# A change to a kernel

A Trainium2 kernel in Tile for eight cores. Each change is traced through the code before it is run; then its result is given, and at the end why.

## The inputs

From the reference program:

~~~python
D_MODEL = 1024
BATCH = 1
SEQ = 512
DEPTH = 2
N_MIXERS = 2
N_SSD = (DEPTH + 1) // 2
N_GMLP = DEPTH // 2
SSD_EXPAND = 2
SSD_INNER = SSD_EXPAND * D_MODEL
SSD_HEADDIM = 64
SSD_HEADS = SSD_INNER // SSD_HEADDIM
SSD_GROUPS = 8
SSD_STATE = 128
SSD_CONV_DIM = SSD_INNER + 2 * SSD_GROUPS * SSD_STATE
SSD_IN_DIM = 2 * SSD_INNER + 2 * SSD_GROUPS * SSD_STATE + SSD_HEADS
CONV_K = 4
CHUNK = 128
DT_MIN = 0.001
DT_MAX = 0.1
GMLP_INNER = 2 * D_MODEL
GMLP_GROUPS = 16
GMLP_GROUP_DIM = GMLP_INNER // GMLP_GROUPS
GMLP_CHUNK = 128
FFN_DIM = int(math.ceil((8 * D_MODEL / 3) / 256) * 256)
PLE_DIM = 256
RMS_EPS = 1e-6
LN_EPS = 1e-5
kernel_name = 'hybrid_ssd_gmlp_trunk'
_first_inputs = setup_float32
_narrow_inputs = setup_float32
~~~

The reference program's inputs, by name, type and shape, before any split over the cores:

~~~text
x: bfloat16 [1, 512, 1024]
p: bfloat16 [2, 1, 512, 256]
norm_mix: bfloat16 [2, 1024]
norm_ffn: bfloat16 [2, 1024]
ssd_w_in: bfloat16 [1, 1024, 6176]
ssd_conv_w: bfloat16 [1, 4, 4096]
ssd_conv_b: bfloat16 [1, 4096]
ssd_dt_bias: bfloat16 [1, 32]
ssd_a_log: bfloat16 [1, 32]
ssd_d: bfloat16 [1, 32]
ssd_norm_w: bfloat16 [1, 2048]
ssd_w_out: bfloat16 [1, 2048, 1024]
gmlp_w_in: bfloat16 [1, 1024, 4096]
gmlp_b_in: bfloat16 [1, 4096]
gmlp_ln_w: bfloat16 [1, 2048]
gmlp_ln_b: bfloat16 [1, 2048]
gmlp_w_s: bfloat16 [1, 16, 128, 128]
gmlp_b_s: bfloat16 [1, 16, 128]
gmlp_w_out: bfloat16 [1, 2048, 1024]
ffn_w_gate: bfloat16 [2, 1024, 2816]
ffn_w_up: bfloat16 [2, 1024, 2816]
ffn_w_down: bfloat16 [2, 2816, 1024]
ple_w_proj: bfloat16 [2, 256, 1024]
ple_norm: bfloat16 [2, 1024]
ple_gate_norm: bfloat16 [2, 1024]
ple_w_gate: bfloat16 [2, 1024, 1024]
final_norm: bfloat16 [1024]
~~~

## The kernel

This version passes the check below. Parts that the changes do not touch are left out, as marked.

~~~python
from concourse import mybir
import concourse.bass as bass
BF = mybir.dt.bfloat16
HF = mybir.dt.float16
F32 = mybir.dt.float32
ALU = mybir.AluOpType
ACT = mybir.ActivationFunctionType
AX = mybir.AxisListType
G = [list(range(8))]
W8 = ("core_a", "core_b", "hbm")
NP = 2
BUFS = {"esq": 1, "ew": 1, "ot": 1, "rws": 1, "sqx": 1, "rwf": 1, "sg": 3, "g": 4, "gss": 4, "xd": 4, "wm": 4, "bt": 4, "xe": 3, "gs": 1, "cbm": 4, "gn": 4}
ROW_TILES = ("esq", "ew", "rws", "rwf", "a2s", "nsq", "nhw", "nrs", "hns")
SSD_TILES = ("sqx", "rh", "dtv", "dtn", "cbm", "wm", "xd", "xe", "bt", "sd", "g", "y1", "gs", "gss", "gn")
HOP = {"PE": 0.2, "DVE": 0.13, "ACT": 0.13, "POOL": 0.13}
class Steps:
    def __init__(self):
        self.free = {"PE": 0.3, "DVE": 0.3, "ACT": 0.3, "POOL": 1.3, "DMA": 1.2}
        self.writes, self.live, self.done = {}, [], {}
        self.end, self.cols, self.filler, self.cur = 0.0, {}, None, None
        self.slots, self.held = {"a": [0.0] * 4, "t": [0.0] * 2, "s": [0.0] * 2}, {}
    def pe_rate(self, t):
        k = int((t + 8.6) / 3.4133)
        if self.cols.get(k - 1, 0) < 3060:
            return 1200.0
        return 2400.0 if self.cols.get(k - 2, 0) < 3060 else 1950.0
    def span(self, ap):
        dims = ap.ap
        width = dims[0][0] or 1
        lo = ap.offset % width if isinstance(ap.offset, int) else 0
        return lo, lo + sum((n - 1) * st for st, n in dims[1:]) + 1
    def ready(self, ap):
        lo, hi = self.span(ap)
        w = self.writes.get(ap.name, {})
        if (lo, hi) in w:
            return w[lo, hi]
        return max((t for (a, b), t in w.items() if a < hi and b > lo), default=0.0)
    def note(self, eng, op, outs, ins):
        n = outs[0].free_size()
        t = max([self.free[eng]] + [self.ready(a) for a in ins])
        if eng == "PE":
            n = ins[-1].free_size() if op == "matmul" else n
            if str(ins[0].dtype).endswith("32"):
                n *= 4
            dur = max(n / self.pe_rate(t), 0.026)
            k = int((t + 8.6) / 3.4133)
            self.cols[k] = self.cols.get(k, 0) + n
        elif eng == "DVE":
            half = all("16" in str(a.dtype) and not a.name.startswith("p") for a in outs + ins)
            dur = 0.07 + n * (0.00026 if op == "tensor_copy" and half else 0.00105)
        elif eng == "ACT":
            dur = 0.15 + n * 0.0007 + (0.1 if len(outs) > 1 else 0)
        else:
            dur = 0.51 + 0.15 * (n - 1) if outs[0].ap[0][1] <= 128 and n <= 2 else 0.14 + n * 0.0017
        self.free[eng] = t + dur
        done = t + dur + HOP[eng]
        self.end = max(self.end, done)
        for o in outs:
            self.writes.setdefault(o.name, {})[self.span(o)] = done
        if eng != "PE":
            for a in ins:
                tag = self.held.pop(a.name, None)
                if tag:
                    self.slots[tag].append(done)
    def alloc(self, tag, name):
        if self.slots[tag]:
            self.slots[tag].remove(min(self.slots[tag]))
        self.held[name] = tag
    def move(self, dst, src, nbytes, rate, lat, after=0.0):
        t = max(self.free["DMA"], after)
        if src is not None:
            t = max(t, self.ready(src) + 0.35)
            self.free["POOL"] = max(self.free["POOL"], self.ready(src)) + 0.1
        self.free["DMA"] = t + nbytes / rate
        self.end = max(self.end, self.free["DMA"] + lat)
        self.writes.setdefault(dst.name, {})[self.span(dst)] = self.free["DMA"] + lat
    def add(self, gen, prio, eng="PE", ready=0.0):
        self.live.append([gen, prio, ready, eng, None])
    def spawn(self, gen, eng, prio=0.5):
        self.add(gen, prio, eng, self.end)
    def fire(self, name, at=None):
        self.done[name] = self.end if at is None else at
    def start(self, th):
        t = max(th[2], self.free[th[3] if th[3] in self.free else "PE"])
        if th[3] not in self.free:
            for tag in th[3][2:]:
                t = max(t, min(self.slots[tag], default=1e9))
        return t
    def run(self):
        while self.live:
            for th in self.live:
                if th[4] is not None and th[4] in self.done:
                    th[2], th[4] = max(th[2], self.done[th[4]]), None
            cands = sorted(((self.start(th), th[1], i) for i, th in enumerate(self.live) if th[4] is None))
            s, _, i = cands[0]
            eng = self.live[i][3][:2]
            same = [(p, t, i) for t, p, i in cands if t <= s + 0.02 and self.live[i][3][:2] == eng]
            th = self.live[min(same)[2]]
            if eng == "PE" and self.filler is not None:
                while self.free["PE"] < s - 0.35:
                    self.filler()
            self.end, self.cur = s, th
            try:
                r = next(th[0])
            except StopIteration:
                self.live.remove(th)
                continue
            if isinstance(r, str):
                th[2], th[3] = self.end, r
            elif isinstance(r[1], str):
                th[2], th[3], th[4] = self.end, r[0], r[1]
            else:
                th[2], th[3] = s + r[1], r[0]
class Engine:
    def __init__(self, steps, real, eng):
        self.steps, self.real, self.eng, self.last = steps, real, eng, None
    def __getattr__(self, op):
        f = getattr(self.real, op)
        def call(*a, **k):
            r = f(*a, **k)
            self.last = r
            if op in ("dma_start", "partition_id", "preload_act_table", "preload_act_table_set", "memset", "affine_select"):
                return r
            aps = [x for x in list(a) + [v for n, v in k.items() if n not in ("out", "accum_out")] if hasattr(x, "free_size")]
            outs = [k[n] for n in ("out", "accum_out") if n in k]
            if "out" not in k:
                outs, aps = [aps[0]] + outs, aps[1:]
            self.steps.note(self.eng, op, outs, aps)
            return r
# ... lines 130 to 146 left out
def kernel(tc, ins, outs):
    nc = tc.nc
    E = Steps()
    V, S, P, T = (Engine(E, r, e) for r, e in ((nc.vector, "DVE"), (nc.scalar, "ACT"), (nc.gpsimd, "POOL"), (nc.tensor, "PE")))
    out = outs[0]
    def dep(later, earlier):
        tc.add_manual_dep(
            later.ins,
            earlier.ins.name,
            mybir.DependencyInfo(mybir.DependencyClass.Sync, mybir.DependencyReason.DATA),
            reason="issue order",
        )
# ... lines 159 to 162 left out
    ):
# ... lines 164 to 167 left out
        class wk:
            @staticmethod
            def tile(shape, dt, name):
                return (tmp0 if name in SSD_TILES else common if name in ROW_TILES else late_cm[1]).tile(shape, dt, name=name, bufs=BUFS.get(name, 2))
        early_cm = tc.sbuf_pool(name="early", bufs=1)
        ep = early_cm.__enter__()
        def ct(shape, dt=BF, name=None):
            return pools[-1].tile(shape, dt, name=name)
        def et(shape, dt=BF, name=None):
            return ep.tile(shape, dt, name=name)
        def pt(shape, dt=F32, tag="a", name="pa"):
            t = ps.tile(shape, dt, tag=tag, name=name, bufs={"a": 4, "t": 2, "s": 2}[tag])
            E.alloc(tag, t[:].name)
            return t
        xr = et([128, 4, 1024], name="xr")
        xin = ins["x"][0].rearrange("(j p) d -> p j d", p=128)
        r2 = lambda a: a.rearrange("l (k c) -> (l k) c", c=128)
        onesf = ct([128, 128], name="onesf")
        V.memset(onesf[:], 1.0)
# ... lines 187 to 190 left out
        def D(out, in_):
            r = nc.sync.dma_start(out=out, in_=in_)
            n = out.partition_size() * out.free_size() * 2
            run = in_.ap[-1][1] * 2
            E.move(out, None, n, 335e3 if run >= 512 else 180e3, 0.9, E.free["PE"] if E.live else 0.0)
            return r
        vr0 = ct([8, 128], name="vr0")
# ... lines 198 to 207 left out
        pid = nc.sync.partition_id()
# ... lines 209 to 246 left out
        V.memset(mhalf[:], -0.5)
        def rsqrt(dst, src):
            p, n = src.shape
            P.tensor_tensor(dst, src, mhalf[0:p, 0:n], ALU.pow)
        wg, wu, wd, wpg, wpp = [], [], [], [], []
        def load_ffn(l):
            g = ct([128, 8, 352], name=f"wg{l}")
            d1 = nc.sync.dma_start(out=g[:], in_=ins["ffn_w_gate"][l].rearrange("(k p) c -> p k c", p=128))
            u = ct([128, 8, 352], name=f"wu{l}")
            nc.sync.dma_start(out=u[:], in_=ins["ffn_w_up"][l].rearrange("(k p) c -> p k c", p=128))
            d = ct([128, 3, 1024], name=f"wd{l}")
            nc.sync.dma_start(out=d[:, 0:2, :], in_=ins["ffn_w_down"][l][0:256, :].rearrange("(k p) c -> p k c", p=128))
            nc.sync.dma_start(out=d[0:96, 2, :], in_=ins["ffn_w_down"][l][256:352, :])
            wg.append(g), wu.append(u), wd.append(d)
        def load_ple(l):
            pp = ct([128, 2, 1024], name=f"wpp{l}")
            nc.sync.dma_start(out=pp[:], in_=ins["ple_w_proj"][l].rearrange("(k p) c -> p k c", p=128))
            pg = ct([128, 8, 1024], name=f"wpg{l}")
            for q in range(2):
                nc.sync.dma_start(out=pg[:, 4 * q : 4 * q + 4, :], in_=ins["ple_w_gate"][l].rearrange("(k p) c -> p k c", p=128)[:, 4 * q : 4 * q + 4, :])
            wpp.append(pp), wpg.append(pg)
# ... lines 268 to 280 left out
        for q in range(NP):
            for s in range(4):
                if s < 2:
                    a2a_d[s, q] = ct([128, 8, 256], HF if s == 0 else BF, name=f"a2a{s}_{q}")
                    ag_d[s, q] = ct([128, 8, 8, 32], HF, name=f"ag{s}_{q}")
                    shared += [a2a_d[s, q][:], ag_d[s, q][:]]
                else:
                    a2a_d[s, q], ag_d[s, q] = a2a_d[1, q], ag_d[s - 2, q]
            st_d[q] = ct([128, 8, 12], F32, name=f"st{q}")
            shared.append(st_d[q][:])
            for j in range(2):
                fin_d[q, j] = ag_d[0, q][:].rearrange("p r o t -> p (r o t)").bitcast(BF)[:, 1024 * j : 1024 * j + 1024]
        with tc.collective(replica_groups=G, shared_outs=shared, sems=11 * NP) as cc:
            sems = list(cc.sems)
            def send(dst, src, **kw):
                sem = sems.pop(0)
                n = dst.partition_size() * dst.free_size() * (4 if str(dst.dtype).endswith("32") else 2)
                E.move(dst, src, n, 360e3, 0.45)
                inc = cc.remote_dma_broadcast_einops(dst, src, remote_sem=sem, **kw)
                cc.wait_inc(sem, inc, acquire=[dst])
            pwm = pt([128, 256], F32, "s", "pss")
            for i in range(13):
                T.matmul(pwm[:], onesf[:], warm[:], start=True, stop=True)
            E.slots[E.held.pop(pwm[:].name)].append(E.free["PE"])
            def start_fillers(tag):
                pw = pt([128, 256], F32, tag, "pss" if tag == "s" else "pt")
                def filler():
                    T.matmul(pw[:], onesf[:], warm[:], start=True, stop=True)
                E.filler = filler
            identf = ct([128, 128], F32, name="identf")
            V.tensor_copy(identf[:], ident[:])
            identh = ct([128, 128], HF, name="identh")
            V.tensor_copy(identh[:], ident[:])
            nm0 = ct([128, 8], F32, name="nm0")
            pv = pt([128, 8], BF, "t", "pt")
            T.transpose(pv[:], vr0[:], ident[0:8, 0:8])
            V.tensor_copy(nm0[:], pv[:])
# ... lines 318 to 323 left out
            nfin = vec[:, 56:64]
            def vecs(dst, src):
                n = dst.shape[1]
                pv = pt([128, n], BF, "t", "pt")
                T.transpose(pv[:], src[:], ident[0:n, 0:n])
                S.copy(dst[:], pv[:])
            hnT = et([128, 8, 512], HF, name="hnT")
            pre = et([128, 4, 515], HF, name="pre")
            V.memset(pre[:, :, 0:3], 0.0)
            rsb = et([128, 512], F32, name="rsb")
            ssx = ct([128, 4], F32, name="ssx")
            rsx = ct([128, 4], F32, name="rsx")
            def x_stats(q):
                for j in (2 * q, 2 * q + 1):
                    sqx = wk.tile([128, 1024], BF, name="sqx")
                    S.activation(sqx[:], xr[:, j, :], ACT.Square, accum_out=ssx[:, j : j + 1])
            def x_half(q, ks):
                for k2 in ks:
                    px = pt([128, 2, 256], BF, "t", "pt")
                    for kk in range(2):
                        k = 2 * k2 + kk
                        for jj in range(2):
                            T.transpose(px[:, kk, 128 * jj : 128 * jj + 128], xr[:, 2 * q + jj, 128 * k : 128 * k + 128], ident[:])
                    for kk in range(2):
                        k = 2 * k2 + kk
                        V.tensor_scalar(hnT[:, k, 256 * q : 256 * q + 256], px[:, kk, :], nmix[0][:, k : k + 1], None, ALU.mult)
            def x_rs(q):
                sl = slice(2 * q, 2 * q + 2)
                V.tensor_scalar(rsx[:, sl], ssx[:, sl], 1.0 / 1024, 1e-6, ALU.mult, ALU.add)
                rsqrt(rsx[:, sl], rsx[:, sl])
            def x_rsb(q):
                pb = pt([128, 256], F32, "s", "pss")
                for jj in range(2):
                    T.matmul(pb[:, 128 * jj : 128 * jj + 128], rsx[:, 2 * q + jj : 2 * q + jj + 1].to_broadcast((128, 128)), identf[:], start=True, stop=True)
                S.copy(rsb[:, 256 * q : 256 * q + 256], pb[:])
            dg = et([128, 4, 4, 128], HF, name="dg")
            dD = et([128, 2, 128], HF, name="dD")
            aneg = ct([128, 4], F32, name="aneg")
            def conv_setup():
# ... lines 363 to 381 left out
            def decay_dt():
# ... lines 383 to 386 left out
                v = wk.tile([128, 4, 4], F32, name="dtv")
                na = wk.tile([128, 4, 4], F32, name="dtn")
# ... lines 389 to 394 left out
            def decay_da(v, na):
                V.scalar_tensor_tensor(dt[:], v[:], 0.0, na[:], ALU.max, ALU.add)
                V.tensor_tensor(dab[:], dt[:], bc4(aneg[:]), ALU.mult)
                pm = pt([128, 4, 12], F32, "s", "pss")
                for j in range(4):
                    for i, mt in enumerate((tri, stri, onesf)):
                        T.matmul(pm[:, j, 4 * i : 4 * i + 4], mt[:], dab[:, j, :], start=True, stop=True)
                S.activation(sm[:], pm[:], ACT.Exp)
            def decay_rh(j):
                rh = wk.tile([128, 4, 128], BF, name="rh")
                V.tensor_tensor(
                    rh[:],
                    tri[:].unsqueeze(1).to_broadcast((128, 4, 128)),
                    dab[:, j, :].unsqueeze(2).to_broadcast((128, 4, 128)),
                    ALU.mult,
                )
                return rh
            def decay_lm(j, rh):
                pl = pt([128, 512], F32, "s", "pss")
                T.matmul(pl[:], stri[:], rh[:], start=True, stop=True)
                S.activation(Lm[:, j, :], pl[:], ACT.Exp)
            def aneg_exp():
                S.activation(aneg[:], hv[:, 1, :], ACT.Exp)
            def aneg_neg():
                V.tensor_scalar(aneg[:], aneg[:], -1.0, None, ALU.mult)
# ... lines 420 to 440 left out
            def in_xbc(q, c):
                t0, N = 256 * q, 256
                w = (wx[:, :, 0:128], wx[:, :, 128:256], wb[:], wc[:])[c]
                pp = pt([128, N])
                for k in range(8):
                    T.matmul(pp[:], w[:, k, :], hnT[:, k, t0 : t0 + N], start=k == 0, stop=k == 7)
                return pp
            def pre_evac(q, c, pp):
                V.tensor_tensor(pre[:, c, 3 + 256 * q : 259 + 256 * q], pp[:], rsb[:, 256 * q : 256 * q + 256], ALU.mult)
# ... lines 450 to 454 left out
                def tail():
                    S.activation(xbc[:, c, t0 : t0 + N], pp[:], ACT.Silu, bias=vec1[:, 16 + c : 17 + c])
                    convs[q] += 1
                    if convs[q] == 4:
                        E.fire(f"conv{q}")
                    return
                    yield
                E.spawn(tail(), "ACT")
            convs = [0, 0]
            def in_z(j):
                pp = pt([128, 256])
                for k in range(8):
                    T.matmul(pp[:], hnT[:, k, 128 * j : 128 * j + 128], wz[:, k, :], start=k == 0, stop=k == 7)
                def tail():
                    S.activation(sz[:, j, :], pp[:], ACT.Silu, scale=rsx[:, j : j + 1])
                    E.fire(f"z{j}")
                    return
                    yield
                E.spawn(tail(), "ACT")
# ... lines 474 to 477 left out
            def state_chain():
                for j in range(3):
# ... lines 480 to 482 left out
                    if j == 0:
                        yield "ACT"
                        S.copy(st[:, 1, :], pst[:])
                    else:
                        yield "DVE"
                        V.tensor_tensor(st[:, j + 1, :], sd[:], pst[:], ALU.add)
                    E.fire(f"st{j + 1}")
                    if j < 2:
                        yield "POOL"
                        sd = wk.tile([128, 256], F32, name="sd")
                        P.tensor_tensor(h4(sd[:]), h4(st[:, j + 1, :]), hb(sm[:, j + 1, 8:12]), ALU.mult)
            def ssd_chunk(j):
                yield ("PEt", f"conv{j // 2}")
                cs = slice(128 * j, 128 * j + 128)
                B, C = xbc[:, 2, cs], xbc[:, 3, cs]
                ptk = pt([128, 640], HF, "t", "pt")
                pcb = ptk[:, 384:640].bitcast(F32)
                for c in range(3):
                    T.transpose(ptk[:, 128 * c : 128 * c + 128], xbc[:, c, cs], identh[:])
                T.matmul(pcb, B, C, start=True, stop=True)
                yield "ACT"
                bts[j] = bt = wk.tile([128, 128], BF, name="bt")
                S.copy(bt[:], ptk[:, 256:384])
                yield ("DVE", 0)
                xd = wk.tile([128, 256], BF, name="xd")
                V.tensor_tensor(h4(xd[:]), h4(ptk[:, 0:256]), hb(dt[:, j, :]), ALU.mult)
                cbm = wk.tile([128, 128], BF, name="cbm")
                V.tensor_tensor(cbm[:], pcb, tri[:], ALU.mult)
                yield ("POOL", 0.45)
                if j < 3:
                    xes[j] = xe = wk.tile([128, 256], BF, name="xe")
                    P.tensor_tensor(h4(xe[:]), h4(xd[:]), hb(sm[:, j, 4:8]), ALU.mult)
                    E.fire(f"xe{j}")
                yield ("DVE", 0.2)
                wm = wk.tile([128, 4, 128], BF, name="wm")
                V.tensor_tensor(wm[:], Lm[:, j, :].rearrange("p (h l) -> p h l", l=128), cbm[:].unsqueeze(1).to_broadcast((128, 4, 128)), ALU.mult)
                yield ("PEa", f"st{j}") if j else "PEa"
                py = pt([128, 2, 256])
                for m in range(2):
                    T.matmul(py[:, 0, 128 * m : 128 * m + 128], xbc[:, m, cs], dD[:, m, :], start=True, stop=False, skip_group_check=True)
                    for hh in (2 * m, 2 * m + 1):
                        T.matmul(py[:, 0, 64 * hh : 64 * hh + 64], wm[:, hh, :], xd[:, 64 * hh : 64 * hh + 64], start=False, stop=True, skip_group_check=True)
                if j > 0:
                    T.matmul(py[:, 1, :], C, st[:, j, :], start=True, stop=True, skip_group_check=True)
                yield ("DVE", f"z{j}")
                g = wk.tile([128, 256], F32, name="g")
                if j > 0:
                    y1 = wk.tile([128, 256], F32, name="y1")
                    V.tensor_tensor(h4(y1[:]), h4(py[:, 1, :]), hb(sm[:, j, 0:4]), ALU.mult)
                    V.tensor_tensor(y1[:], y1[:], py[:, 0, :], ALU.add)
                    V.tensor_tensor(g[:], y1[:], sz[:, j, :], ALU.mult)
                else:
                    V.tensor_tensor(g[:], py[:, 0, :], sz[:, j, :], ALU.mult)
                yield "ACT"
                gs = wk.tile([128, 256], BF, name="gs")
                ss = wk.tile([128, 1], F32, name="gss")
                S.activation(gs[:], g[:], ACT.Square, accum_out=ss[:])
                yield "DVE"
                V.tensor_scalar(ss[:], ss[:], 1.0 / 256, 1e-5, ALU.mult, ALU.add)
                yield "POOL"
                rsqrt(ss[:], ss[:])
                yield "DVE"
                gn = wk.tile([128, 256], HF, name="gn")
                V.tensor_scalar(gn[:], g[:], ss[:], None, ALU.mult)
                yield "PEt"
                pg = pt([128, 2, 128], HF, "t", "pt")
                for m in range(2):
                    T.transpose(pg[:, m, :], gn[:, 128 * m : 128 * m + 128], identh[:])
                yield "ACT"
                S.activation(yT[:, 0, cs], pg[:, 0, :], ACT.Copy, scale=vec1[:, 20:21])
                yield ("DVE", 0)
                V.tensor_scalar(yT[:, 1, cs], pg[:, 1, :], vec1[:, 21:22], None, ALU.mult)
                E.fire(f"y{j}")
            def partial_send(s, q, rows, movs, prio):
                src = wk.tile([128, 8, 8, 32], HF if s == 0 else BF, "a2s")
                left = [4]
                def evac(o2, pp):
                    dst = src[:, :, 2 * o2 : 2 * o2 + 2, :].rearrange("p s o t -> p o s t")
                    sv = pp[:].rearrange("p o (s t) -> p o s t", t=32)
                    if o2 % 2:
                        S.copy(dst, sv)
                    else:
                        V.tensor_copy(dst, sv)
                    left[0] -= 1
                    if not left[0]:
                        E.fire(f"a2s{s}{q}")
                    return
                    yield
                for o2 in range(4):
                    if o2:
                        yield ("PEa", 0)
                    pp = pt([128, 2, 256])
                    for oo in range(2):
                        o = 2 * o2 + oo
                        for i, (w, mv) in enumerate(zip(rows, movs)):
                            T.matmul(pp[:, oo, :], w[:, 128 * o : 128 * o + 128], mv, start=i == 0, stop=i == len(movs) - 1)
                    E.spawn(evac(o2, pp), "ACT" if o2 % 2 else "DVE")
                yield ("POOL", f"a2s{s}{q}")
                send(a2a_d[s, q][:], src[:].rearrange("p s o t -> p s (o t)"), rearrange="R p S f -> S p R f")
                E.cur[1] = prio
            def rows_of(q):
                return h[:, :, 32 * q : 32 * q + 32]
            def reduce_rows(s, q):
                yield "PEa"
                pp = pt([128, 8, 32])
                for r in range(8):
                    T.matmul(pp[:].rearrange("p o t -> p (o t)"), ident[:], a2a_d[s, q][:, r, :], start=r == 0, stop=r == 7)
                yield "DVE"
                hr = rows_of(q)
                V.tensor_tensor(hr, hr, pp[:], ALU.add)
            def square_rows(q):
                sq = wk.tile([128, 8, 32], BF, name="nsq")
                S.activation(sq[:], rows_of(q), ACT.Square)
                return sq
            def spread(rs, nt):
                pb = pt([128, nt], F32, "s", "pss")
                T.matmul(pb[:], rs[:].to_broadcast((nt, 128)), identf[0:nt, 0:nt], start=True, stop=True)
                return pb
            def norm_rs(nt, sq, up=1.0):
                yield "PEs"
                pn = pt([nt, 1], F32, "s", "pss")
                for o in range(8):
                    T.matmul(pn[:], sq[:, o, :], onesf[:, 0:1], start=o == 0, stop=o == 7)
                yield "DVE"
                rs = wk.tile([nt, 1], F32, name="nrs")
                V.tensor_scalar(rs[:], pn[:], 1.0 / 1024 / up**2, 1e-6 / up**2, ALU.mult, ALU.add)
                yield "POOL"
                rsqrt(rs[:], rs[:])
                return rs
            def norm_send(s, q, w):
                yield "ACT"
                sq = square_rows(q)
                yield ("DVE", 0)
                hr = rows_of(q)
                hw = wk.tile([128, 8, 32], F32, name="nhw")
                V.tensor_tensor(hw[:], hr, w.unsqueeze(2).to_broadcast((128, 8, 32)), ALU.mult)
                rs = yield from norm_rs(32, sq)
                yield "PEs"
                pb = spread(rs, 32)
                yield "DVE"
                hn = wk.tile([128, 8, 32], HF, name="hns")
                V.tensor_tensor(hn[:], hw[:], pb[:].unsqueeze(1).to_broadcast((128, 8, 32)), ALU.mult)
                yield "POOL"
                send(ag_d[s, q][:].rearrange("p r o t -> p r (o t)"), hn[:].rearrange("p o t -> p (o t)"), repeat="R p f -> S p R f")
                E.cur[1] = 2 + s + q / 10
            def ffn(l, s_in, s_out, q):
                d = ag_d[s_in, q]
                mid = wk.tile([128, 3, 256], BF, name="mid")
                def gate(t, M, pgu):
                    sg = wk.tile([128, 256], F32, name="sg")
                    S.activation(sg[:M, :], pgu[:M, 0, :], ACT.Silu)
                    yield ("DVE", f"up{l}{q}{t}")
                    V.tensor_tensor(mid[:M, t, :], sg[:M, :], pgu[:M, 1, :], ALU.mult)
                    E.fire(f"mid{l}{q}{t}")
                for t in range(3):
                    M = 128 if t < 2 else 96
                    yield "PEa" if t == 0 else ("PEa", 0)
                    pgu = pt([128, 2, 256])
                    for i, w in enumerate((wg[l], wu[l])):
                        if i:
                            yield ("PE", 0)
                        for k in range(8):
                            T.matmul(pgu[:M, i, :], w[:, k, 128 * t : 128 * t + M], d[:, :, k, :], start=k == 0, stop=k == 7)
                        if i == 0:
                            E.spawn(gate(t, M, pgu), "ACT")
                        else:
                            E.fire(f"up{l}{q}{t}")
                rows = [wd[l][:, 0, :], wd[l][:, 1, :], wd[l][0:96, 2, :]]
                movs = [mid[:, 0, :], mid[:, 1, :], mid[0:96, 2, :]]
                yield ("PEa", f"mid{l}{q}2")
                yield from partial_send(s_out, q, rows, movs, q / 10)
            eh = ct([128, 2, 8, 64], F32, name="eh")
            def ple_embed(l):
                pe = pt([128, 8, 64])
                for o in range(8):
                    for k in range(2):
                        T.matmul(pe[:, o, :], wpp[l][:, k, 128 * o : 128 * o + 128], pT[:, 2 * l + k, :], start=k == 0, stop=k == 1)
                yield "ACT"
                sq = wk.tile([128, 8, 64], BF, name="esq")
                S.activation(sq[:], pe[:], ACT.Square)
                yield ("DVE", 0.6)
                ew = wk.tile([128, 8, 64], F32, name="ew")
                V.scalar_tensor_tensor(ew[:], pe[:], 0.5, nple[l].unsqueeze(2).to_broadcast((128, 8, 64)), ALU.mult, ALU.mult)
                rs = yield from norm_rs(64, sq)
                yield "PEs"
                pb = spread(rs, 64)
                yield "DVE"
                V.tensor_tensor(eh[:, l, :, :], ew[:], pb[:].unsqueeze(1).to_broadcast((128, 8, 64)), ALU.mult)
                E.fire(f"embed{l}")
            def ple(l, q):
                hr = rows_of(q)
                e = eh[:, l, :, 32 * q : 32 * q + 32]
                yield ("DVE", f"embed{l}")
                hg = wk.tile([128, 8, 32], HF, name="hg")
                V.scalar_tensor_tensor(hg[:], hr, 1.0 / 16, nplg[l].unsqueeze(2).to_broadcast((128, 8, 32)), ALU.mult, ALU.mult)
                base = wk.tile([128, 8, 32], F32, name="pbase")
                rb = wk.tile([128, 32], F32, name="prb")
                def side():
                    sq = square_rows(q)
                    rs = yield from norm_rs(32, sq)
                    yield "PEs"
                    pb = spread(rs, 32)
                    yield "DVE"
                    V.tensor_copy(rb[:], pb[:])
                    E.fire(f"rb{l}{q}")
                    yield "POOL"
                    P.tensor_tensor(base[:], hr, e, ALU.add)
                    E.fire(f"base{l}{q}")
                E.add(side(), q / 10 - 0.05, "ACT", E.cur[2])
                yield "PEa"
                pp = pt([128, 8, 32])
                for o in range(8):
                    for k in range(8):
                        T.matmul(pp[:, o, :], wpg[l][:, k, 128 * o : 128 * o + 128], hg[:, k, :], start=k == 0, stop=k == 7)
                    if o == 3:
                        yield ("PE", 0)
                yield ("DVE", f"rb{l}{q}")
                th = wk.tile([128, 8, 32], F32, name="pth")
                V.tensor_tensor(th[:], pp[:], rb[:].unsqueeze(1).to_broadcast((128, 8, 32)), ALU.mult)
                yield "ACT"
                S.activation(th[:], th[:], ACT.Tanh, scale=8.0)
                yield ("DVE", f"base{l}{q}")
                V.tensor_tensor(th[:], th[:], e, ALU.mult)
                V.tensor_tensor(hr, base[:], th[:], ALU.add)
            wsT = ct([128, 2, 128], name="wsT")
            Cg = ct([128, 2, 128], F32, name="Cg")
            def gmlp_setup():
# ... lines 710 to 720 left out
                rws = wk.tile([1, 2, 2, 128], BF, name="rws")
                rwf = wk.tile([1, 2, 128], F32, name="rwf")
# ... lines 723 to 736 left out
            def gmlp(q):
                d = ag_d[1, q]
                wgi, wgo = gw
                vv = wk.tile([128, 2, 256], F32, name="vv")
                bst = wk.tile([128, 2, 6], F32, name="bst")
                uu = wk.tile([128, 2, 256], BF, name="uu")
                def gather(jj):
                    dc = wk.tile([128, 8, 128], HF, name="dc")
                    V.tensor_copy(dc[:].rearrange("p k (r i) -> p k r i", i=16), d[:, :, :, 16 * jj : 16 * jj + 16].rearrange("p r k i -> p k r i"))
                    return dc
                left = [2]
                def v_tail(jj, pp):
                    S.activation(vv[:, jj, :], pp[:], ACT.Gelu)
                    yield "DVE"
                    V.bn_stats(bst[:, jj, :], vv[:, jj, :])
                    left[0] -= 1
                    if not left[0]:
                        yield "POOL"
                        send(st_d[q][:], bst[:].rearrange("p j s -> p (j s)"), repeat="R p f -> S p R f")
                        E.fire(f"stats{q}")
                def v_part(jj, dc):
                    pp = pt([128, 256])
                    for k in range(8):
                        T.matmul(pp[:], dc[:, k, :], wgi[:, k, 256:512], start=k == 0, stop=False)
                    T.matmul(pp[:], onesf[0:1, :], bvv[:], start=False, stop=True)
                    E.spawn(v_tail(jj, pp), "ACT")
                def u_tail(g, pu):
                    S.activation(
                        uu[:, g, :].rearrange("p (j r i) -> p r j i", j=2, i=16),
                        pu[:].rearrange("p (r j i) -> p r j i", j=2, i=16),
                        ACT.Gelu,
                        bias=vec[:, 64 + g : 65 + g],
                    )
                    E.fire(f"uu{q}{g}")
                    return
                    yield
                def u_part(g):
                    pu = pt([128, 256])
                    for k in range(8):
                        T.matmul(pu[:], wgi[:, k, 128 * g : 128 * g + 128], d[:, :, k, :], start=k == 0, stop=k == 7)
                    E.spawn(u_tail(g, pu), "ACT")
                yield "DVE"
                dcs = [gather(0), gather(1)]
                yield ("PEa", 0)
                u_part(0)
                yield ("PEa", 0.3)
                v_part(0, dcs[0])
                yield ("PEa", 0.3)
                v_part(1, dcs[1])
                yield ("PEa", 0)
                u_part(1)
                E.cur[1] = q / 10
                yield ("DVE", f"stats{q}")
                mv = wk.tile([128, 2, 2], F32, name="mv")
                rs = wk.tile([128, 2], F32, name="lrs")
                vn = wk.tile([128, 2, 256], BF, name="vn")
                agg = wk.tile([128, 2, 8, 6], F32, name="agg")
# ... lines 794 to 796 left out
                V.tensor_scalar(rs[:], mv[:, :, 1], 1e-5, None, ALU.add)
                yield "POOL"
                rsqrt(rs[:], rs[:])
                yield "DVE"
                for jj in range(2):
                    V.tensor_scalar(vn[:, jj, :], vv[:, jj, :], mv[:, jj, 0:1], rs[:, jj : jj + 1], ALU.subtract, ALU.mult)
                gm = wk.tile([128, 2, 256], BF, name="gm")
                left2 = [2]
                def m_tail(g, pm):
                    m1 = wk.tile([128, 2, 128], F32, name="m1")
                    V.scalar_tensor_tensor(m1[:], pm[:], vec[:, 66 + g : 67 + g], Cg[:, g, :].unsqueeze(1).to_broadcast((128, 2, 128)), ALU.mult, ALU.add)
                    yield ("DVE", f"uu{q}{g}")
                    V.tensor_tensor(gm[:, g, :], m1[:].rearrange("p j t -> p (j t)"), uu[:, g, :], ALU.mult)
                    left2[0] -= 1
                    if not left2[0]:
                        E.fire(f"gm{q}")
                for g in range(2):
                    yield "PEa" if g == 0 else ("PEa", 0)
# ... lines 815 to 819 left out
                movs = [gm[:, g, :].rearrange("p (j r i) -> p r j i", j=2, i=16) for g in range(2)]
                yield from partial_send(2, q, [wgo[:, g, :] for g in range(2)], movs, q / 10)
            def final_rows(q):
                hr = rows_of(q)
                yield "DVE"
                hw = wk.tile([128, 8, 32], HF, name="hg")
                V.scalar_tensor_tensor(hw[:], hr, 1.0 / 64, nfin.unsqueeze(2).to_broadcast((128, 8, 32)), ALU.mult, ALU.mult)
                pf = []
                def turn():
                    for i in range(2):
                        if i:
                            yield ("PEa", 0)
                        pf.append(pt([32, 512]))
                        for o in range(4):
                            T.matmul(pf[i][:, 128 * o : 128 * o + 128], hw[:, 4 * i + o, :], identh[:], start=True, stop=True)
                    E.fire(f"pf{q}")
                E.spawn(turn(), "PEa", q / 10)
                yield ("ACT", 0)
                sq = square_rows(q)
                rs = yield from norm_rs(32, sq, 64.0)
                yield ("DVE", f"pf{q}")
                ot = wk.tile([32, 1024], BF, name="ot")
                V.tensor_scalar(ot[:, 0:512], pf[0][:], rs[:], None, ALU.mult)
                yield ("ACT", 0)
                S.activation(ot[:, 512:1024], pf[1][:], ACT.Copy, scale=rs[:])
                yield "POOL"
                for j in range(2):
                    send(fin_d[q, j], ot[16 * j : 16 * j + 16, :], repeat="R p f -> S (R p) f")
                for j in range(2):
                    c = 2 * q + j
                    D(out=out[0, 128 * c : 128 * c + 128, :], in_=fin_d[q, j])
            def front():
# ... lines 852 to 864 left out
                v, na = decay_dt()
                p0.append(in_xbc(0, 1))
                pre_evac(0, 0, p0[0])
                x_rsb(1)
                decay_da(v, na)
                p0.append(in_xbc(0, 2))
                rh = [decay_rh(0), decay_rh(1)]
                pre_evac(0, 1, p0[1])
# ... lines 873 to 904 left out
            def part(q):
                yield ("PE", f"y{2 * q}")
                yield ("PEa", f"y{2 * q + 1}")
                movs = [yT[:, m, 256 * q : 256 * q + 256].rearrange("p (j r i) -> p r j i", j=2, i=16) for m in range(2)]
                yield from partial_send(0, q, [wo[:, m, :] for m in range(2)], movs, q / 10)
                left.remove(q)
                if not left:
                    switch()
                yield ("PE", "own")
                yield from reduce_rows(0, q)
                yield from norm_send(0, q, nffn[0])
                yield ("PE", "late")
                yield from ffn(0, 0, 1, q)
                yield from reduce_rows(1, q)
                yield from ple(0, q)
                yield from norm_send(1, q, nmix[1])
                yield from gmlp(q)
                yield from reduce_rows(2, q)
                yield from norm_send(2, q, nffn[1])
                yield from ffn(1, 2, 3, q)
                yield from reduce_rows(3, q)
                yield from ple(1, q)
                yield from final_rows(q)
            def switch():
                early_cm.__exit__(None, None, None)
                tmp_cm.__exit__(None, None, None)
                late_cm.append(tc.sbuf_pool(name="late", bufs=1, reuse_waits="tile"))
                pools.append(late_cm[0].__enter__())
                late_cm.append(pools[-1])
                E.fire("late", E.free["PE"])
                E.add(load_thread(), -2, "PE", E.end)
            def load_thread():
                wgi = ct([128, 8, 512], name="wgi")
                wgo = ct([128, 2, 1024], name="wgo")
                g = ct([128, 8, 352], name="wg1")
                u = ct([128, 8, 352], name="wu1")
                d = ct([128, 3, 1024], name="wd1")
                pp = ct([128, 2, 1024], name="wpp1")
                pg = ct([128, 8, 1024], name="wpg1")
                gw.extend((wgi, wgo))
                wg.append(g), wu.append(u), wd.append(d), wpp.append(pp), wpg.append(pg)
                kp = lambda a: a.rearrange("(k p) c -> p k c", p=128)
                gin = ins["gmlp_w_in"][0]
                jobs = [
                    (wgi[:, :, 256:512], kp(gin[:, bass.ds(pid * 256 + 2048, 256)])),
                    (wgi[:, :, 0:256], kp(gin[:, bass.ds(pid * 256, 256)])),
                    (wgo[:], kp(ins["gmlp_w_out"][0])),
                    (pp[:], kp(ins["ple_w_proj"][1])),
                ]
                for t, n in ((g, "ffn_w_gate"), (u, "ffn_w_up")):
                    for i in range(2):
                        jobs.append((t[:, 4 * i : 4 * i + 4, :], kp(ins[n][1])[:, 4 * i : 4 * i + 4, :]))
                jobs.append((d[:, 0:2, :], kp(ins["ffn_w_down"][1][0:256, :])))
                jobs.append((d[0:96, 2, :], ins["ffn_w_down"][1][256:352, :]))
                for i in range(4):
                    jobs.append((pg[:, 2 * i : 2 * i + 2, :], kp(ins["ple_w_gate"][1])[:, 2 * i : 2 * i + 2, :]))
                for n, (dst, src) in enumerate(jobs):
                    dep(D(out=dst, in_=src), T.last)
                    if n == 3:
                        E.fire("wpp1", E.free["DMA"] + 1)
                    yield ("PE", 2.6)
            def embed_thread():
                yield ("PEt", "y1")
                vecs(vec, vr2)
                yield ("PEt", 0)
                yield from own_rows()
                E.fire("own")
                yield ("PEa", "y3")
                start_fillers("t")
                E.slots["s"].append(E.end)
                yield from ple_embed(0)
                yield from gmlp_setup()
                yield ("PEa", "wpp1")
                yield from ple_embed(1)
            E.add(front(), 8)
            E.add(state_chain(), 0.9)
# ... lines 981 to 984 left out
            E.add(embed_thread(), 2.5)
            with tc.manual_schedule(engines={getattr(mybir.EngineType, e) for e in ("PE", "DVE", "Activation", "Pool", "SP")}):
                E.run()
            late_cm[0].__exit__(None, None, None)
~~~

## The check

Each version is built for the chip and then run in the instruction-level simulator with its race detector on. The run must end, and the outputs must be finite and agree with the reference within bounds. A version can fail by a data race, a semaphore race, a deadlock, NaN or inf, wrong values, a read of memory that it has not written, or a refusal by the build. The simulator fills memory that was never written with NaN and refuses most reads of bytes that still belong to an earlier tile. Tile gives a tile its slot at its first write; tiles of one tag take their slots in the order in which the code first writes them, while other ready work may be reordered; a deadlock over slots is found when the kernel is built.

## Change 1, to the kernel above

~~~diff
--- before.py
+++ after.py
@@ -59,13 +59,14 @@
             self.writes.setdefault(o.name, {})[self.span(o)] = done
         if eng != "PE":
             for a in ins:
-                tag = self.held.pop(a.name, None)
-                if tag:
-                    self.slots[tag].append(done)
-    def alloc(self, tag, name):
+                if a.name in self.held:
+                    self.held[a.name][1] -= 1
+                    if not self.held[a.name][1]:
+                        self.slots[self.held.pop(a.name)[0]].append(done)
+    def alloc(self, tag, name, reads):
         if self.slots[tag]:
             self.slots[tag].remove(min(self.slots[tag]))
-        self.held[name] = tag
+        self.held[name] = [tag, reads]
     def move(self, dst, src, nbytes, rate, lat, after=0.0):
         t = max(self.free["DMA"], after)
         if src is not None:
@@ -94,7 +95,7 @@
             cands = sorted(((self.start(th), th[1], i) for i, th in enumerate(self.live) if th[4] is None))
             s, _, i = cands[0]
             eng = self.live[i][3][:2]
-            same = [(p, t, i) for t, p, i in cands if t <= s + 0.02 and self.live[i][3][:2] == eng]
+            same = [(p, t, i) for t, p, i in cands if t <= s + (0.12 if eng == "PE" else 0.02) and self.live[i][3][:2] == eng]
             th = self.live[min(same)[2]]
             if eng == "PE" and self.filler is not None:
                 while self.free["PE"] < s - 0.35:
@@ -175,9 +176,9 @@
             return pools[-1].tile(shape, dt, name=name)
         def et(shape, dt=BF, name=None):
             return ep.tile(shape, dt, name=name)
-        def pt(shape, dt=F32, tag="a", name="pa"):
+        def pt(shape, dt=F32, tag="a", name="pa", reads=1):
             t = ps.tile(shape, dt, tag=tag, name=name, bufs={"a": 4, "t": 2, "s": 2}[tag])
-            E.alloc(tag, t[:].name)
+            E.alloc(tag, t[:].name, reads)
             return t
         xr = et([128, 4, 1024], name="xr")
         xin = ins["x"][0].rearrange("(j p) d -> p j d", p=128)
@@ -301,7 +302,7 @@
             pwm = pt([128, 256], F32, "s", "pss")
             for i in range(13):
                 T.matmul(pwm[:], onesf[:], warm[:], start=True, stop=True)
-            E.slots[E.held.pop(pwm[:].name)].append(E.free["PE"])
+            E.slots[E.held.pop(pwm[:].name)[0]].append(E.free["PE"])
             def start_fillers(tag):
                 pw = pt([128, 256], F32, tag, "pss" if tag == "s" else "pt")
                 def filler():
@@ -339,7 +340,7 @@
                     S.activation(sqx[:], xr[:, j, :], ACT.Square, accum_out=ssx[:, j : j + 1])
             def x_half(q, ks):
                 for k2 in ks:
-                    px = pt([128, 2, 256], BF, "t", "pt")
+                    px = pt([128, 2, 256], BF, "t", "pt", 2)
                     for kk in range(2):
                         k = 2 * k2 + kk
                         for jj in range(2):
@@ -495,7 +496,7 @@
                 yield ("PEt", f"conv{j // 2}")
                 cs = slice(128 * j, 128 * j + 128)
                 B, C = xbc[:, 2, cs], xbc[:, 3, cs]
-                ptk = pt([128, 640], HF, "t", "pt")
+                ptk = pt([128, 640], HF, "t", "pt", 3)
                 pcb = ptk[:, 384:640].bitcast(F32)
                 for c in range(3):
                     T.transpose(ptk[:, 128 * c : 128 * c + 128], xbc[:, c, cs], identh[:])
@@ -517,7 +518,7 @@
                 wm = wk.tile([128, 4, 128], BF, name="wm")
                 V.tensor_tensor(wm[:], Lm[:, j, :].rearrange("p (h l) -> p h l", l=128), cbm[:].unsqueeze(1).to_broadcast((128, 4, 128)), ALU.mult)
                 yield ("PEa", f"st{j}") if j else "PEa"
-                py = pt([128, 2, 256])
+                py = pt([128, 2, 256], reads=2 if j else 1)
                 for m in range(2):
                     T.matmul(py[:, 0, 128 * m : 128 * m + 128], xbc[:, m, cs], dD[:, m, :], start=True, stop=False, skip_group_check=True)
                     for hh in (2 * m, 2 * m + 1):
@@ -545,7 +546,7 @@
                 gn = wk.tile([128, 256], HF, name="gn")
                 V.tensor_scalar(gn[:], g[:], ss[:], None, ALU.mult)
                 yield "PEt"
-                pg = pt([128, 2, 128], HF, "t", "pt")
+                pg = pt([128, 2, 128], HF, "t", "pt", 2)
                 for m in range(2):
                     T.transpose(pg[:, m, :], gn[:, 128 * m : 128 * m + 128], identh[:])
                 yield "ACT"
@@ -573,6 +574,8 @@
                         yield ("PEa", 0)
                     pp = pt([128, 2, 256])
                     for oo in range(2):
+                        if oo:
+                            yield ("PE", 0)
                         o = 2 * o2 + oo
                         for i, (w, mv) in enumerate(zip(rows, movs)):
                             T.matmul(pp[:, oo, :], w[:, 128 * o : 128 * o + 128], mv, start=i == 0, stop=i == len(movs) - 1)
@@ -580,6 +583,7 @@
                 yield ("POOL", f"a2s{s}{q}")
                 send(a2a_d[s, q][:], src[:].rearrange("p s o t -> p s (o t)"), rearrange="R p S f -> S p R f")
                 E.cur[1] = prio
+                E.fire(f"sent{s}{q}", E.free["POOL"])
             def rows_of(q):
                 return h[:, :, 32 * q : 32 * q + 32]
             def reduce_rows(s, q):
@@ -637,12 +641,14 @@
                 for t in range(3):
                     M = 128 if t < 2 else 96
                     yield "PEa" if t == 0 else ("PEa", 0)
-                    pgu = pt([128, 2, 256])
+                    pgu = pt([128, 2, 256], reads=2)
                     for i, w in enumerate((wg[l], wu[l])):
                         if i:
                             yield ("PE", 0)
                         for k in range(8):
                             T.matmul(pgu[:M, i, :], w[:, k, 128 * t : 128 * t + M], d[:, :, k, :], start=k == 0, stop=k == 7)
+                            if k == 3:
+                                yield ("PE", 0)
                         if i == 0:
                             E.spawn(gate(t, M, pgu), "ACT")
                         else:
@@ -653,7 +659,7 @@
                 yield from partial_send(s_out, q, rows, movs, q / 10)
             eh = ct([128, 2, 8, 64], F32, name="eh")
             def ple_embed(l):
-                pe = pt([128, 8, 64])
+                pe = pt([128, 8, 64], reads=2)
                 for o in range(8):
                     for k in range(2):
                         T.matmul(pe[:, o, :], wpp[l][:, k, 128 * o : 128 * o + 128], pT[:, 2 * l + k, :], start=k == 0, stop=k == 1)
@@ -758,6 +764,8 @@
                     pp = pt([128, 256])
                     for k in range(8):
                         T.matmul(pp[:], dc[:, k, :], wgi[:, k, 256:512], start=k == 0, stop=False)
+                        if k == 3:
+                            yield ("PE", 0)
                     T.matmul(pp[:], onesf[0:1, :], bvv[:], start=False, stop=True)
                     E.spawn(v_tail(jj, pp), "ACT")
                 def u_tail(g, pu):
@@ -774,17 +782,19 @@
                     pu = pt([128, 256])
                     for k in range(8):
                         T.matmul(pu[:], wgi[:, k, 128 * g : 128 * g + 128], d[:, :, k, :], start=k == 0, stop=k == 7)
+                        if k == 3:
+                            yield ("PE", 0)
                     E.spawn(u_tail(g, pu), "ACT")
                 yield "DVE"
                 dcs = [gather(0), gather(1)]
                 yield ("PEa", 0)
-                u_part(0)
+                yield from u_part(0)
                 yield ("PEa", 0.3)
-                v_part(0, dcs[0])
+                yield from v_part(0, dcs[0])
                 yield ("PEa", 0.3)
-                v_part(1, dcs[1])
+                yield from v_part(1, dcs[1])
                 yield ("PEa", 0)
-                u_part(1)
+                yield from u_part(1)
                 E.cur[1] = q / 10
                 yield ("DVE", f"stats{q}")
                 mv = wk.tile([128, 2, 2], F32, name="mv")
@@ -842,7 +852,7 @@
                 V.tensor_scalar(ot[:, 0:512], pf[0][:], rs[:], None, ALU.mult)
                 yield ("ACT", 0)
                 S.activation(ot[:, 512:1024], pf[1][:], ACT.Copy, scale=rs[:])
-                yield "POOL"
+                yield "POOL" if q else ("POOL", "sent31")
                 for j in range(2):
                     send(fin_d[q, j], ot[16 * j : 16 * j + 16, :], repeat="R p f -> S (R p) f")
                 for j in range(2):
@@ -922,6 +932,7 @@
                 yield from reduce_rows(2, q)
                 yield from norm_send(2, q, nffn[1])
                 yield from ffn(1, 2, 3, q)
+                E.cur[1] = 4.5 - 4.4 * q
                 yield from reduce_rows(3, q)
                 yield from ple(1, q)
                 yield from final_rows(q)
@@ -945,24 +956,25 @@
                 wg.append(g), wu.append(u), wd.append(d), wpp.append(pp), wpg.append(pg)
                 kp = lambda a: a.rearrange("(k p) c -> p k c", p=128)
                 gin = ins["gmlp_w_in"][0]
-                jobs = [
-                    (wgi[:, :, 256:512], kp(gin[:, bass.ds(pid * 256 + 2048, 256)])),
-                    (wgi[:, :, 0:256], kp(gin[:, bass.ds(pid * 256, 256)])),
-                    (wgo[:], kp(ins["gmlp_w_out"][0])),
-                    (pp[:], kp(ins["ple_w_proj"][1])),
-                ]
+                jobs = []
+                def piece(t, src, step, c=slice(None)):
+                    for k in range(0, t.shape[1], step):
+                        jobs.append((t[:, k : k + step, c], src[:, k : k + step, :]))
+                for c in (256, 0):
+                    piece(wgi, kp(gin[:, bass.ds(pid * 256 + 8 * c, 256)]), 4, slice(c, c + 256))
+                piece(wgo, kp(ins["gmlp_w_out"][0]), 1)
+                piece(pp, kp(ins["ple_w_proj"][1]), 1)
+                early = len(jobs)
                 for t, n in ((g, "ffn_w_gate"), (u, "ffn_w_up")):
-                    for i in range(2):
-                        jobs.append((t[:, 4 * i : 4 * i + 4, :], kp(ins[n][1])[:, 4 * i : 4 * i + 4, :]))
-                jobs.append((d[:, 0:2, :], kp(ins["ffn_w_down"][1][0:256, :])))
+                    piece(t, kp(ins[n][1]), 2)
+                piece(d[:, 0:2, :], kp(ins["ffn_w_down"][1][0:256, :]), 1)
                 jobs.append((d[0:96, 2, :], ins["ffn_w_down"][1][256:352, :]))
-                for i in range(4):
-                    jobs.append((pg[:, 2 * i : 2 * i + 2, :], kp(ins["ple_w_gate"][1])[:, 2 * i : 2 * i + 2, :]))
+                piece(pg, kp(ins["ple_w_gate"][1]), 1)
                 for n, (dst, src) in enumerate(jobs):
                     dep(D(out=dst, in_=src), T.last)
-                    if n == 3:
+                    if n == early - 1:
                         E.fire("wpp1", E.free["DMA"] + 1)
-                    yield ("PE", 2.6)
+                    yield ("PE", 1.3)
             def embed_thread():
                 yield ("PEt", "y1")
                 vecs(vec, vr2)
~~~

### Trace

1. The diff, hunk by hunk:
   - `note`/`alloc`: `held[name]` becomes `[tag, reads]`, and a model slot returns after `reads` non-PE reads.
   - `run`: the tie window for PE candidates goes from 0.02 to 0.12.
   - `pt`: new `reads=1`. The warm-up pop takes `[0]`.
   - Tiles `px` (2), `ptk` (3), `py` (2 or 1), `pg` (2), `pgu` (2) and `pe` (2): PSUM tags "t" and "a".
   - `partial_send`: a yield between the halves of `pp`, and an event `sent{s}{q}`.
   - `ffn`, `v_part`, `u_part`: a yield after k==3, inside an accumulation group. The last two become generators.
   - `final_rows`: q=0 waits for "sent31" before its sends.
   - `part`: priority 4.5 for q=0 and 0.1 for q=1 after `ffn(1, ...)`.
   - `load_thread`: 14 DMAs become smaller pieces, one per 1.3.

2. Read counts. A count too high would leave a tag empty, make `start` return 1e9, and send the filler loop running.
   - `px`: two `V.tensor_scalar`, kk=0 and 1, so 2.
   - `ptk`: `S.copy(bt...)`, `xd`, and `cbm` through `pcb`, so 3. The third counts if `pcb`, a bitcast view, keeps the tile's name; it is a view of that tile's bytes, and no printed line renames it.
   - `py`: for j=0 only `g` reads it; for j>0 the two `y1` operations read it, then `g` reads `y1`.
   - `pg`: one ACT and one DVE read.
   - `pgu`: the Silu on half 0 and the product on half 1.
   - `pe`: Square and `ew`.
   - Of the tiles left at 1 in the printed code, `pp` in `reduce_rows`, `ple` and `evac`, `pn`, `pb` and `pf` have one reader each.

   Every raised count matches its readers. The warm-up tile is read by nobody and its pop is adapted.

3. Does the new count make a slot wait more dangerous? Formerly `pgu` returned its model slot at the Silu, possibly before its second half was written. A later "PEa" tile could then be traced on PE ahead of matmuls which that slot's release needs. Now the slot returns only once both readers are traced. A holder resumes with `("PE", 0)`, which asks for no slot, so four holders of "a" can all finish. `ssd_chunk` holds `ptk` through ACT and DVE yields only, then asks for `pg`; chunks 0 and 1 holding both "t" slots release them without a third. The slot order is safer than before.

4. Yields inside groups. `u_part`: k=0 has `start=True`, k=3 yields, and k=4..7 accumulate; `v_part` ends with the bias matmul. What can run on PE between? Matmuls into other tiles, or the filler into `pw`. `[128, 256]` F32 takes 1024 bytes, padded to one bank, and two live tiles never share a bank. The Trainium skill's PSUM page says that `first_mm` clears only the bank of its output, so an intervening start leaves the open group's bits. Closed for these two.

5. `pgu` has two halves of 1024 bytes in one 2 KiB bank. Half 0 ends at k=7 with stop, `gate` is spawned, then half 1 starts. The new yield at i=1, k=3 allows the Silu on `pgu[:M, 0, :]` to be traced between k=3 and k=4. Does the start of half 1 hurt half 0? It clears bits, not data, and nothing accumulates into half 0 afterwards. Does ACT collide with PE in the bank? Tile orders two engines on one bank, so k=4 waits for the Silu, and the Silu's read of `pgu` waits only for matmuls already issued: no cycle through this bank. The skill's PSUM page allows a synchronised read in the middle of a group, and the columns read belong to a finished group. The bits of half 1, set by k=0, stay set, as ACT does not touch them.

6. `partial_send`: oo=0 stops at its last i, the yield follows, and oo=1 starts in the same bank. Half 0 is complete and `evac` is spawned only after both halves, so both are written before the read. `left` still counts four evacuations.

7. `v_part` and `u_part` contain yields now; is any call left plain, which would build nothing? All four calls are `yield from`. Their order is u0, v0, v1, u1, as before. `dc` has 2 slots, so q=1's gathers wait for q=0's `v_part` matmuls. If q=1's gather were traced on DVE before q=0's `v_part(1)`, DVE would wait on PE. PE in turn must not need a later DVE read for its slot. Before gathering, q=1 has to complete reduction, `ple`, normalisation and a broadcast. Meanwhile q=0 needs four half-groups of about 0.5 each, and priority decides only within 0.12. An overtake is thus unlikely, though part of `gmlp` is left out.

8. "sent31": `partial_send(3, 1)` fires `f"sent{s}{q}"` with s=3, q=1, which is the awaited string. Does `part(1)` need anything that `final_rows(0)` still holds? By the wait, `pf` and `rs` have been read by the DVE and ACT operations already traced. `ot` has one slot and q=0's stays live until its sends. Could q=1 write `ot` first on DVE? That write comes after `reduce_rows(3,1)`, `ple` and a normalisation, all after the event, so q=0's Pool sends become ready several microseconds earlier. Even if traced later, of `ot` those sends need only the earlier writes. Closed. Semaphores pop in trace order and the number of `send` calls is unchanged.

9. Remote buffers. `fin_d[q, j]` aliases `ag_d[0, q]`, which is `ag_d[2, q]`, read in `ffn(1, 2, 3, q)`. A core sends fin only after `reduce_rows(3, q)`, which needs all peers' partials, made after their reads. `a2a_d[2]` and `a2a_d[3]` reuse `a2a_d[1]`; each send follows an all-core gather made after the preceding reduction. Swapping priorities between q=0 and q=1 does not cross these, since buffers are per q.

10. Loads. `piece(wgi, ..., 4, slice(c, c+256))`: c=256 gives source offset 2048 and columns 256:512; c=0 gives 0 and 0:256. k=0 and 4 cover 8. `wgo` and `pp` take 2 pieces each, so `early` = 8 and n=7 fires "wpp1" after `pp`'s last piece. `g` and `u` take 4 each; `d` takes 2 plus `d[0:96, 2, :]`; `pg` takes 8: 27 jobs. Every byte the consumers read is covered. Are reads traced after the writes? 27 × 1.3 is about 35, against 14 × 2.6 = 36. `wgi` finishes at about 3.9, while `gmlp` follows `ffn(0)`, two exchanges and `ple`. Delay per job is bounded by one PE piece, and priority -2 wins ties. `wg1` finishes near 14 to 25, well before the second FFN.

11. Ranking. No certain fault was found. The riskiest new access is the Silu on half 0 of `pgu` amid half 1's group, closed by Tile's bank ordering and by `start=k == 0` clearing bits only. The residual risk is a slot cycle from the new interleaving in `gmlp`, or a name mismatch on `pcb`. The forecast is a pass.

Verdict before the run: it passes the check (chance of passing: 80 in 100).

### Result

The version passed the check.

## Why change 1 passed

A near version deadlocked:

~~~text
concourse.bass_interp.DeadlockException: Deadlock detected!
Tile pt_680 (needed by I-681, InstMatmult from kernel.py::120) is waiting for a slot of tag 't' of pool 'ps' (bufs=2); all of that tag's slots are held by pt_646, pt_675.
If the tiles on a line above must be live at the same time, raise bufs= for their tag or give some of them another tag.
Core 0, ins I-682, InstMatmult from kernel.py::120 deadlocked waiting for instruction I-681, InstMatmult from kernel.py::120 to start in instruction I-682
Core 0, ins I-685, InstMatmult from kernel.py::120 deadlocked waiting for instruction I-682, InstMatmult from kernel.py::120 to start in instruction I-685
[cut]
~~~

From that version to this one (the hunks that bear on the fault; 4 others are left out):

~~~diff
--- before.py
+++ after.py
@@ -60,11 +60,12 @@
         if eng != "PE":
             for a in ins:
-                tag = self.held.pop(a.name, None)
-                if tag:
-                    self.slots[tag].append(done)
-    def alloc(self, tag, name):
+                if a.name in self.held:
+                    self.held[a.name][1] -= 1
+                    if not self.held[a.name][1]:
+                        self.slots[self.held.pop(a.name)[0]].append(done)
+    def alloc(self, tag, name, reads):
         if self.slots[tag]:
             self.slots[tag].remove(min(self.slots[tag]))
-        self.held[name] = tag
+        self.held[name] = [tag, reads]
     def move(self, dst, src, nbytes, rate, lat, after=0.0):
         t = max(self.free["DMA"], after)
@@ -176,7 +177,7 @@
         def et(shape, dt=BF, name=None):
             return ep.tile(shape, dt, name=name)
-        def pt(shape, dt=F32, tag="a", name="pa"):
+        def pt(shape, dt=F32, tag="a", name="pa", reads=1):
             t = ps.tile(shape, dt, tag=tag, name=name, bufs={"a": 4, "t": 2, "s": 2}[tag])
-            E.alloc(tag, t[:].name)
+            E.alloc(tag, t[:].name, reads)
             return t
         xr = et([128, 4, 1024], name="xr")
@@ -340,5 +341,5 @@
             def x_half(q, ks):
                 for k2 in ks:
-                    px = pt([128, 2, 256], BF, "t", "pt")
+                    px = pt([128, 2, 256], BF, "t", "pt", 2)
                     for kk in range(2):
                         k = 2 * k2 + kk
@@ -496,5 +497,5 @@
                 cs = slice(128 * j, 128 * j + 128)
                 B, C = xbc[:, 2, cs], xbc[:, 3, cs]
-                ptk = pt([128, 640], HF, "t", "pt")
+                ptk = pt([128, 640], HF, "t", "pt", 3)
                 pcb = ptk[:, 384:640].bitcast(F32)
                 for c in range(3):
@@ -546,5 +547,5 @@
                 V.tensor_scalar(gn[:], g[:], ss[:], None, ALU.mult)
                 yield "PEt"
-                pg = pt([128, 2, 128], HF, "t", "pt")
+                pg = pt([128, 2, 128], HF, "t", "pt", 2)
                 for m in range(2):
                     T.transpose(pg[:, m, :], gn[:, 128 * m : 128 * m + 128], identh[:])
~~~

The order most easily broken is that of PSUM tag "t", which has two slots. `run` starts a thread waiting on `"PEt"` only when the model shows a free slot, and the traced order is then fixed on PE. The deciding rule is Tile's: a slot is released only after every access to its tile, so a model that returns it sooner can let a later tile be traced on PE ahead of work which that slot's release needs.

In the near version `tag = self.held.pop(a.name, None)` returned it at the first non-PE read. `ptk` is read by `S.copy(bt[:], ...)`, then by `xd` and `cbm`; `pg` and `px` have two reads. A third "t" tile could thus be traced with readers still to come. The message fits this: `pt_680` waits while `pt_646` and `pt_675` hold both slots, and matmuls I-682 and I-685 queue behind I-681. Likely a remaining read depends on PE work behind I-681; the message names neither the tiles' code nor that read.

Here `self.held[a.name][1] -= 1` returns the slot only at zero, with 3 reads for `ptk` and 2 for `pg` and `px`. The kernel before the change had the early return too. Likely its 0.02 window and coarser PE pieces protected it by giving an order that fitted; the 0.12 window and added yields alter that order. Which of them triggers the deadlock is not run.

On a chip. No chip run of this version is shown, and a pass in the simulator leaves that open.

The trace in hindsight. The forecast was right. Steps 2 and 3 decided it: the counts match the readers, and step 3 states the early-return hazard, though on `pgu` and "PEa" while the near version failed on tag "t".

Step 7 is false in "four half-groups": up to the end of q=0's `v_part(1)` come `u_part(0)`, `v_part(0)` and `v_part(1)`, six halves of four matmuls plus the bias matmuls.

Step 3 is too broad in "A holder resumes with `("PE", 0)`, which asks for no slot". That holds for `pgu` and for `pp` in `partial_send`, but `turn` in `final_rows` holds `pf[0]` while it yields `("PEa", 0)` for `pf[1]`, and the reads of `py` wait for `z{j}`, whose `in_z` takes an "a" tile itself.

Step 7's "unlikely" and step 10's load timing were estimates; `gmlp` and `front` are partly left out. The pass settles that no slot cycle arises in this version's order. It also shows that `pcb` keeps the name of `ptk`: otherwise the count of 3 would be too high and leave tag "t" empty, as in step 2.

To carry over. When a change reorders PE work under a hand-written slot model, count every non-PE reader of each multi-read PSUM tile, and check that the model returns the slot at the last read rather than the first.
